# A change to a kernel

A Trainium2 kernel in raw Bass. Each change is traced through the code before it is run; then its result is given, and at the end why.

## The inputs

From the reference program:

~~~python
D_MODEL = 1024
BATCH = 1
SEQ = 512
DEPTH = 1
DEC_BATCH = 8
DEC_SEQ = 1
PAST_LEN = 1024
PAGE_SIZE = 128
MIX_WIDTH = D_MODEL
RWKV_WIDTH = MIX_WIDTH // 2
RWKV_HEAD = 64
RWKV_HEADS = RWKV_WIDTH // RWKV_HEAD
W_LORA = 64
A_LORA = 64
G_LORA = 128
RWKV_COLS = 3 * RWKV_WIDTH + W_LORA + A_LORA + G_LORA
SWA_WIDTH = MIX_WIDTH - RWKV_WIDTH
SWA_HEAD = 64
SWA_HEADS = SWA_WIDTH // SWA_HEAD
SWA_KV_HEADS = 2
KV_WIDTH = SWA_KV_HEADS * SWA_HEAD
SWA_COLS = SWA_WIDTH + 2 * KV_WIDTH
IN_COLS = RWKV_COLS + SWA_COLS
WINDOW = 128
BLOCK = 128
ROPE_THETA = 10000.0
MEM_TOKENS = 256
X_HEADS = 4
X_HEAD = 128
X_WIDTH = X_HEADS * X_HEAD
N_GROUPS = 4
EXPERTS_PER_GROUP = 8
TOP_K = 2
EXPERT_HIDDEN = 128
NORM_EPS = 1e-5
GN_EPS = 64e-5
L2_EPS = 1e-12
kernel_name = 'hymba_rwkv7_swa_sink_hmoe_step'
F32 = jnp.float32
~~~

The reference program's inputs, by name, type and shape:

~~~text
x_prompt: float32 [1, 512, 1024]
x_sample: float32 [8, 1, 1024]
mem_prompt: float32 [1, 256, 1024]
state_rwkv_shift: float32 [1, 8, 1792]
state_rwkv_wkv: float32 [1, 8, 8, 64, 64]
cache_swa_k: float32 [1, 8, 128, 2, 64]
cache_swa_v: float32 [1, 8, 128, 2, 64]
cache_mem_k: float32 [1, 8, 256, 4, 128]
cache_mem_v: float32 [1, 8, 256, 4, 128]
norm_mix: float32 [1, 1024]
w_in: float32 [1, 1024, 2560]
mu_shift: float32 [1, 1792]
w_decay0: float32 [1, 512]
w_decay_up: float32 [1, 64, 512]
a0: float32 [1, 512]
w_a_up: float32 [1, 64, 512]
w_g_up: float32 [1, 128, 512]
k_k: float32 [1, 512]
k_a: float32 [1, 512]
r_k: float32 [1, 8, 64]
ln_x_w: float32 [1, 512]
ln_x_b: float32 [1, 512]
attn_sink: float32 [1, 8]
w_out: float32 [1, 1024, 1024]
norm_cross: float32 [1, 1024]
norm_mem: float32 [1, 1024]
w_cq: float32 [1, 1024, 512]
w_ck: float32 [1, 1024, 512]
w_cv: float32 [1, 1024, 512]
w_co: float32 [1, 512, 1024]
norm_ffn: float32 [1, 1024]
w_group_router: float32 [1, 1024, 4]
b_group_router: float32 [1, 4]
w_expert_router: float32 [1, 1024, 32]
b_expert_router: float32 [1, 32]
w_exp_gate: float32 [1, 4, 8, 1024, 128]
w_exp_up: float32 [1, 4, 8, 1024, 128]
w_exp_down: float32 [1, 4, 8, 128, 1024]
norm_final: float32 [1024]
~~~

## The kernel

This version passes the check below. Parts that the changes do not touch are left out, as marked.

~~~python
from contextlib import ExitStack
import numpy as np
import concourse.bass as bass
from concourse import mybir
F32 = mybir.dt.float32
I32 = mybir.dt.int32
U32 = mybir.dt.uint32
ALU = mybir.AluOpType
ACT = mybir.ActivationFunctionType
X = mybir.AxisListType.X
P = 128
D = 1024
KD = D // P
SEQ = 512
NS = 8
NT = SEQ + NS
HALF = NT // 2
TILES = SEQ // P
H = 8
HD = 64
PAIRS = H // 2
CH = 64
NCH = SEQ // CH
RW = 14
# ... lines 25 to 34 left out
FH = 128
PAIRS_E = 2 * NT
BS = 64
# ... lines 38 to 78 left out
def bank_plan():
# ... lines 80 to 82 left out
    for what, n in FRONT_ORDER:
# ... lines 84 to 95 left out
    g += [(("tokV", t), "a") for t in range(TILES)]
    for what, t, n in RECUR_ORDER:
        if what == "level":
            for q in range(2):
                if n > 0:
                    g += [(("XM", t, q, n), "v")]
                if n < 4:
                    g += [(("MM", t, q, n), "a")]
                if n < 5:
# ... lines 105 to 116 stand in the diff
                  "vk": [(("vtok",), "a"), (("kvout",), "a")],
                  "ws": [(("s", t, e, i), "v") for e in range(2) for i in range(2)],
                  "wp": [(("pT", t, i), "a") for i in range(4)] + [(("o", t), "a")]}[what]
    g += [(("wkvT",), "a"), (("ysT",), "v")]
# ... lines 121 to 131 left out
        what, n = step
# ... lines 133 to 151 left out
def small_kernel(nc, A, O):
    plan = bank_plan()
    place = {key: n for n, (key, _) in enumerate(plan)}
# ... lines 155 to 158 left out
    with ExitStack() as ctx:
        def sem(name):
            return ctx.enter_context(nc.semaphore(name))
        arena = ctx.enter_context(nc.sbuf_tensor("arena", [P, 53166], F32))
        at = {}
# ... lines 164 to 170 left out
        ident = region("ident", P)
        bones = region("bones", P)
        maskAB = region("maskAB", 4 * P).rearrange("p (a t) -> p a t", a=4)
# ... lines 174 to 195 left out
        ring = [region(f"ring{i}", 4096) for i in range(3)]
        PR = region("PR", RW * (NT + 1)).rearrange("p (j n) -> p j n", j=RW)
        SQ = region("SQ", SW * NT).rearrange("p (j n) -> p j n", j=SW)
        B0 = region("B0", 4 * NT).rearrange("p (c n) -> p c n", c=4)
# ... lines 200 to 202 left out
        tokV = region("tokV", TILES * 512).rearrange("p (t n) -> p t n", t=TILES)
        STr = region("ST", 9 * 256)
        ST = STr.rearrange("p (s c i) -> p s c i", s=9, c=4)
        assert at["_end"] <= 53166, at["_end"]
        memT = arena[:, at["hB"]:at["hB"] + KD * MT].rearrange("p (k n) -> p k n", k=KD)
        memX = arena[:, at["hB"] + 2080:at["hB"] + 2080 + 2048].rearrange("p (t n) -> p t n", t=2)
        mkS = arena[:, at["hB"] + 2080:at["hB"] + 2080 + 1024].rearrange("p (t n) -> p t n", t=2)
        junk = arena[:, at["B0"]:at["B0"] + D]
        prow = arena[:, at["B0"] + 1100:at["B0"] + 1100 + P]
        srow = arena[:, at["B1"]:at["B1"] + RCOLS]
        sg = arena[:, at["x"]:at["x"] + 2080].rearrange("p (c n) -> p c n", c=4)
        aa = arena[:, at["x"] + 2080:at["x"] + 4160].rearrange("p (c n) -> p c n", c=4)
        reset = arena[:, at["x"] + 4160:at["x"] + 4160 + SEQ]
        tmp = [arena[:, at["x"] + 4672 + i * NT:at["x"] + 4672 + (i + 1) * NT] for i in range(9)]
        assert at["x"] + 4672 + 9 * NT <= at["_end"] and at["tokV"] == at["x"] + 5 * D
# ... lines 218 to 229 stand in the diff
        Gt = ring[2][:, 2048:2560]
        WT = ring[2][:, 2560:3072].rearrange("p (c t) -> p c t", c=4)
        Ut = ring[2][:, 3072:3584]
        yT = hB
        SS = arena[:, at["hB"] + 2080:at["hB"] + 2080 + 2048].rearrange("p (i j) -> p i j", i=32)
        Stmp = ring[0][:, 0:2048].rearrange("p (i j) -> p i j", i=32)
        sv = ring[0][:, 3072:3072 + 5 * HD].rearrange("p (a j) -> p a j", a=5)
        svv = ring[0][:, 3400:3432]
# ... lines 238 to 246 stand in the diff
        PTa = hAf[:, 1552:3600].rearrange("p (h a q) -> p h a q", h=H, a=2)
        PTc = arena[:, at["tokV"]:at["tokV"] + 1024].rearrange("p (h a q) -> p h a q", h=XH, a=2)
        kvO = hAf[:, 3600:3984]
        Sm = [ring[2][:, 2048 * i:2048 * (i + 1)] for i in range(2)]
        ropeT = lora[:, 0:HALF]
        SmW = [arena[:, at[f"B{1 - i}"]:at[f"B{1 - i}"] + 2048] for i in range(2)]
        ysq = ring[2][:, 0:4 * NT].rearrange("p (c n) -> p c n", c=4)
        ydev = B0
        gateS = hAf[:, 1552:1552 + 4 * NT].rearrange("p (c n) -> p c n", c=4)
        wrows = at["PR"] + 4 * (NT + 1)
        Kc = arena[:, wrows:wrows + 1024].rearrange("p (b n) -> p b n", b=NS)
# ... lines 258 to 334 left out
        vec_d = nc.dram_tensor("vec_d", (6, NS, 512), F32, kind="Internal").ap()
        hn_d = nc.dram_tensor("hn_d", (NT, D), F32, kind="Internal").ap()
        pair_d = nc.dram_tensor("pair_d", (PAIRS_E, D), F32, kind="Internal").ap()
        half_rows = pair_d.rearrange("n (h d) -> (n h) d", h=2)
        ys_d = nc.dram_tensor("ys_d", (NS, 512), F32, kind="Internal").ap()
# ... lines 340 to 345 stand in the diff
        s_w = [sem(f"weights_loaded{i}") for i in range(3)]
        s_sq = sem("row_norms_ready")
        s_eps = sem("eps_set")
# ... lines 349 to 364 left out
        s_bv = sem("bonus_applied")
        s_st = sem("state_ready")
        s_svd = sem("sample_vectors_out")
        s_svl = sem("sample_vectors_in")
        s_ss = sem("sample_states_done")
# ... lines 370 to 426 left out
        def reuse(pe, key):
            n = place[key]
            if n >= BANKS:
                e, k = rank[plan[n - BANKS][0]]
                pe.wait_ge(evac[e], k)
            return bank(key)
        def filled(eng, key):
            eng.wait_ge(full, place[key] + 1)
            return bank(key)
        def done(eng, key):
            e, k = rank[key]
            eng.wait_ge(evac[e], k)
# ... lines 439 to 471 left out
        def _(sp):
            c = A["c_tables"]
            sp.dma_start(ident, c[:, 0:P]).then_inc(s_par, 16)
            r = 0
            for name, n in PAR_ROWS:
                src = A[name][0]
                if name == "r_k":
                    src = src.rearrange("h d -> (h d)")
                sp.dma_start(prow[r:r + n, :], src.rearrange("(r c) -> r c", c=P)).then_inc(s_par, 16)
                r += n
            sp.dma_start(srow[0:NS, :], A["state_rwkv_shift"][0]).then_inc(s_par, 16)
            for i, name in enumerate(("norm_mix", "norm_mem", "norm_cross", "norm_ffn")):
                sp.dma_start(gains[:, i, :], A[name][0].rearrange("(p k) -> p k", k=KD)).then_inc(s_par, 16)
# ... lines 485 to 487 left out
            for i in range(3):
                key, s, src, k = loads[i]
                sp.dma_start(weights(key, k), src).then_inc(s_w[s], 16)
                if i == 0:
                    sp.dma_start(arena[:, P:at["gains"]], c[:, P:at["gains"]]).then_inc(s_const, 16)
                    sp.dma_start(memX, A["mem_prompt"][0].rearrange("(t p) n -> p t n", p=P)).then_inc(s_mem, 16)
                    sp.dma_start(lora[0:64, :], A["w_decay_up"][0]).then_inc(s_const, 16)
                    sp.dma_start(lora[64:128, :], A["w_a_up"][0]).then_inc(s_const, 16)
                    sp.dma_start(gup, A["w_g_up"][0]).then_inc(s_const, 16)
            row = A["attn_sink"]
            sp.dma_start(sinks[:, 0:H], bass.AP(row.tensor, row.offset, [[0, P], [1, H]])).then_inc(s_sink, 16)
            sp.dma_start(sinks[0:64, H:H + 1], bass.AP(row.tensor, row.offset, [[0, NS], [1, H], [1, 1]])) \
                .then_inc(s_sink, 16)
            for i in range(3, n_early):
                key, s, src, k = loads[i]
                prev = [l[0] for l in loads[:i] if l[1] == s][-1]
                sp.wait_ge(full, place[last_use[prev]] + 1)
                sp.dma_start(weights(key, k), src).then_inc(s_w[s], 16)
# ... lines 506 to 520 left out
            sp.dma_start(vec_d.rearrange("a b n -> b a n"), svt6).then_inc(s_svd, 16)
            sp.wait_ge(s_svd, 16)
            for a in range(5):
                src = vec_d[a].rearrange("b (h j) -> (b h) j", j=HD)
                src = bass.AP(src.tensor, src.offset, [[HD, NS * H], [0, 2], [1, HD]])
                sp.dma_start(sv[:, a, :], src).then_inc(s_svl, 16)
            sp.dma_start(svv, vec_d[5].rearrange("b (q i) -> (b q) i", i=32)).then_inc(s_svl, 16)
            sp.wait_ge(s_ss, 1)
            sp.dma_start(O["sample_wkv"][0].rearrange("b h (u i) j -> (b h u) (i j)", u=2),
                         SS.rearrange("p i j -> p (i j)")).then_inc(s_sso, 16)
# ... lines 531 to 539 stand in the diff
            done(sp, ("kvout",))
            sp.dma_start(O["prompt_swa_k"][0, 0].rearrange("p h d -> p (h d)"), kvO[:, 0:P]).then_inc(s_kvw, 16)
            sp.dma_start(O["prompt_swa_v"][0, 0].rearrange("p h d -> p (h d)"), vtok[:, 3, :]).then_inc(s_kvw, 16)
            for i, kv in enumerate("kv"):
# ... lines 544 to 546 left out
            for kv, dst in (("k", Kc), ("v", Vc)):
                for lo, hi in ((0, 112), (112, P - 1)):
                    sp.dma_start(dst[lo:hi, :, :],
                                 A[f"cache_swa_{kv}"][0, :, lo + 1:hi + 1].rearrange("b p h d -> p b (h d)")) \
# ... lines 551 to 556 left out
            sp.dma_start(O["prompt_wkv"][0, 0].rearrange("h i j -> i h j"),
                         wkvO.rearrange("i (h j) -> i h j", h=H)).then_inc(s_wkvo, 16)
            done(sp, ("ysT",))
            for i in (n_early + 1, n_early):
                key, s, src, k = loads[i]
                if i == n_early + 1:
                    sp.wait_ge(s_wkvo, 16)
                sp.dma_start(weights(key, k), src).then_inc(s_w[s], 16)
            def memory_load(kv, b, dst, signal):
                src = A[f"cache_mem_{kv}"][0, b]
                sp.dma_start(dst, src.rearrange("(a p) h d -> p a (h d)", p=P)).then_inc(signal, 16)
# ... lines 568 to 570 left out
            for i in range(n_early + 2, n_early + 4):
                key, s, src, k = loads[i]
                if key == ("w_co",):
                    sp.wait_ge(full, place[("wo", 4, 1)] + 1)
                sp.dma_start(weights(key, k), src).then_inc(s_w[s], 16)
            sp.wait_ge(full, place[("q", 3, 1)] + 1)
# ... lines 577 to 592 left out
            for t in range(T5):
                R = tile_rows(t)
                sp.wait_ge(s_xn2, 6 + t)
                sp.dma_start(hn_d[t * P:t * P + R, :], xn[t % 2][0:R, :]).then_inc(s_hn[t % 2], 16)
            sp.wait_ge(full, place[("wc", 4, 1)] + 1)
# ... lines 598 to 603 left out
            sp.wait_ge(full, place[("xT3", 4, 1)] + 1)
# ... lines 605 to 623 left out
            for t in range(T5):
                R = tile_rows(t)
                sp.dma_start(ydt[t][0:R, :, :], prow_d[t * P:t * P + R]).then_inc(s_yl[t], 16)
            for t in range(T5):
                R = tile_rows(t)
                sp.wait_ge(s_res, t + 1)
                dst = O["y_prompt"][0, t * P:(t + 1) * P, :] if t < TILES else O["y_sample"][:, 0, :]
                sp.dma_start(dst, x[0:R, t, :]).then_inc(s_out, 16)
# ... lines 632 to 637 stand in the diff
            for n in range(NCH):
                cols = slice(n * CH, (n + 1) * CH)
                inv = small[:, 8:40].rearrange("p (c n) -> p c n", c=4)[:, :, n:n + 1].to_broadcast([P, 4, CH])
                pool.tensor_tensor(Bt[:, :, cols], B1[:, :, cols], inv, ALU.mult).then_inc(s_tilde, 1)
                pool.tensor_tensor(Kt[:, :, cols], PR[:, 4:8, 1 + n * CH:1 + (n + 1) * CH], inv, ALU.mult) \
# ... lines 643 to 657 left out
            tt(SS, SS, Stmp, ALU.add).then_inc(s_ss, 1)
# ... lines 659 to 696 left out
        def _(pe):
            last = [None]
            def mm(out, lhsT, rhs, start=True, stop=True):
                last[0] = pe.matmul(out, lhsT, rhs, start=start, stop=stop, skip_group_check=True)
            def tr(out, in_):
                n = in_.shape[0]
                last[0] = pe.transpose(out, in_, ident[0:n, 0:n])
            def close():
                last[0].then_inc(full, 1)
            pe.wait_ge(s_par, 16 * 14)
# ... lines 707 to 713 left out
            for t in range(TILES + 1):
                R = tile_rows(t)
# ... lines 716 to 742 left out
            def lora_products():
                pe.wait_ge(s_const, 64)
# ... lines 745 to 798 left out
            for i in range(6):
                o = reuse(pe, ("svec", i))
                for c in range(4):
                    src = (B0[:, c, SEQ:NT], B1[:, c, SEQ:NT], PR[:, 4 + c, 1 + SEQ:1 + NT], wS[:, c, :],
                           PR[:, c, 1 + SEQ:1 + NT], PR[:, 8 + c, 1 + SEQ:1 + NT])[i]
                    tr(o[0:NS, c * P:(c + 1) * P], src)
                close()
            for t in range(TILES):
                o = reuse(pe, ("tokV", t))
                for c in range(4):
                    tr(o[:, c * P:(c + 1) * P], PR[:, 8 + c, 1 + t * P:1 + (t + 1) * P])
                close()
            def by_token(t, _):
                for i, src in enumerate((B0, B1, PR[:, 4:8, :])):
                    o = reuse(pe, ("tok", t, i))
                    off = 1 if i == 2 else 0
# ... lines 815 to 844 stand in the diff
                            done(pe, ("MM", t, q, k - 1))
                        if k == 1:
# ... lines 847 to 924 stand in the diff
                close()
            def rotated_key(i, s):
                for key, a in (("rka", 1), ("rkb", 3)):
# ... lines 928 to 930 left out
            def window_values(*_):
                o = reuse(pe, ("vtok",))
                for t in range(TILES):
                    tr(o[:, t * P:(t + 1) * P], SQ[:, 5, t * P:(t + 1) * P])
# ... lines 935 to 972 left out
            steps = {"rq": rotated_query, "rk": rotated_key, "vk": window_values, "ws": window_scores,
                     "wp": window_outputs, "sample": lambda *_: None,
                     "tok": by_token, "AB": chunk_products, "N0": first_N, "level": level, "fin": last_products,
                     "U": updates, "S": state, "Y": outputs}
# ... lines 977 to 980 left out
            for c in range(4):
                tr(o[0:64, c * P:(c + 1) * P], ST[:, 8, c, :])
            close()
            pe.wait_ge(s_ysl, 16)
            o = reuse(pe, ("ysT",))
            for c in range(4):
# ... lines 987 to 993 stand in the diff
                    mm(o[:, 0:HALF], bones, yT[:, c, s * HALF:(s + 1) * HALF])
                    close()
            for c in range(4):
                for s in range(2):
                    o = reuse(pe, ("gate", c, s))
                    mm(o[:, 0:HALF], gup[:, c * P:(c + 1) * P], PR[:, 13, 1 + s * HALF:1 + (s + 1) * HALF])
# ... lines 1000 to 1029 left out
            def output_share(t, n, chunks, start):
                R = tile_rows(t)
# ... lines 1032 to 1064 left out
            def rows_transposed(key, first, t):
                R = tile_rows(t)
# ... lines 1067 to 1154 left out
            def cross_output(t):
                R = tile_rows(t)
# ... lines 1157 to 1185 left out
            for t in range(T5):
                R = tile_rows(t)
# ... lines 1188 to 1213 left out
            def gate_up_products(b):
                w = we[b % NW]
                for k in range(KD):
                    for g in range(2):
                        lo = k * FH + BS * g
# ... lines 1219 to 1222 left out
            def activation_transposed():
                for g in range(2):
                    rows = slice(BS * g, BS * g + BS)
# ... lines 1226 to 1275 left out
        def _(act):
# ... lines 1277 to 1282 left out
            for t in range(TILES + 1):
                R = tile_rows(t)
# ... lines 1285 to 1311 left out
            for what, n in FRONT_ORDER:
                if what == "proj":
                    from_psum([("proj", n, s) for s in range(2)], projected)
                elif what == "lora_in":
                    act.wait_ge(s_mix, 2)
                    link(act.activation(PR[0:64, 12, 1:1 + NT], PR[0:64, 12, 1:1 + NT], ACT.Tanh))
                    act.activation(PR[:, 13, 1:1 + NT], PR[:, 13, 1:1 + NT], ACT.Sigmoid).then_inc(s_act, 1)
# ... lines 1319 to 1334 left out
            for i in range(4):
                o = filled(act, ("shift_out", i))
                n = min(4, RW - 4 * i) * P
                act.copy(shiftO[:, i * 512:i * 512 + n], o[0:9, 0:n]).then_inc(evac["a"], 1)
            for i in range(6):
                o = filled(act, ("svec", i))
                act.copy(svt6[:, i, :], o[0:NS, :]).then_inc(evac["a"], 1)
            act.wait_ge(s_shout, 32)
            for t in range(TILES):
                o = filled(act, ("tokV", t))
                act.copy(tokV[:, t, :], o[:, :]).then_inc(evac["a"], 1)
# ... lines 1346 to 1356 left out
            for what, t, n in RECUR_ORDER:
                if what == "vk":
                    o = filled(act, ("vtok",))
                    act.copy(vtok, o[:, :].rearrange("p (t n) -> p t n", t=4)).then_inc(evac["a"], 1)
                    o = filled(act, ("kvout",))
                    link(act.copy(kvO[:, 0:P], o[:, 0:P]))
                    act.copy(kvO[0:NS, P:3 * P], o[0:NS, P:3 * P]).then_inc(evac["a"], 1)
                elif what == "ws":
                    exps(t, P, H, P if t == 0 else 2 * P, True)
                elif what == "wp":
                    na = 1 if t == 0 else 2
                    for i in range(4):
                        o = filled(act, ("pT", t, i))
                        act.copy(PTa[:, 2 * i:2 * i + 2, 0:na, :],
# ... lines 1371 to 1375 left out
                    act.copy(yT[:, 4:8, t * P:(t + 1) * P], o[:, :].rearrange("p (c q) -> p c q", c=4)) \
                        .then_inc(evac["a"], 1)
                elif what == "tok":
# ... lines 1379 to 1405 stand in the diff
            act.wait_ge(s_newkv, 32)
            for c in range(4):
                for s in range(2):
                    o = filled(act, ("gate", c, s))
                    act.copy(gateS[:, c, s * HALF:(s + 1) * HALF], o[:, 0:HALF]).then_inc(evac["a"], 1)
            for c in range(4):
                for s in range(2):
                    o = filled(act, ("var", c, s))
                    act.activation(ydev[:, c, s * HALF:(s + 1) * HALF], o[:, 0:HALF], ACT.Sqrt, scale=1.0 / HD,
# ... lines 1415 to 1420 left out
            def row_norm(key, t):
                R = tile_rows(t)
# ... lines 1423 to 1428 left out
            for h in range(XH):
                for s in range(2):
                    o = filled(act, ("q", h, s))
                    act.copy(qT[:, h, s * HALF:(s + 1) * HALF], o[:, 0:HALF]).then_inc(evac["a"], 1)
            for what, n in CROSS_ORDER:
# ... lines 1434 to 1452 left out
                elif what == "qrow":
                    o = filled(act, ("qrow",))
                    act.copy(qrow, o[0:NS, :]).then_inc(evac["a"], 1)
            for step in WC_ORDER:
                if step == "csT":
                    exps(9, 32, 1, MT, False)
                elif step == "co":
                    for i in (0, 1):
                        o = filled(act, ("co", i))
                        act.copy(coS[i], o[:, :]).then_inc(evac["a"], 1)
# ... lines 1463 to 1469 left out
            for b in range(NE):
# ... lines 1471 to 1473 left out
                act.copy(actT, bA[:, 0:BS]).then_inc(s_aa, 1)
# ... lines 1475 to 1477 left out
                act.copy(yb[b % NB3], bY[b % 2][:, :]).then_inc(s_ay, 1)
            beyond = act.value_load(eidI[0:1, OVER:OVER + 1], min_val=0, max_val=OVER)
            with act.If(beyond > 0):
                act.wait_ge(s_ys[0], 16 * (NE // NB3))
                with act.Fori(0, OVER) as n:
# ... lines 1483 to 1485 left out
                    act.copy(actT, bA[:, 0:BS]).then_inc(s_oA, 1)
                    act.wait_ge(s_oP, n * 4 + 4)
                    act.copy(yb[0], bY[0][:, :]).then_inc(s_oA, 1)
            with act.Else():
                act.wait_ge(s_pY, NE)
            for t in range(T5):
                R = tile_rows(t)
# ... lines 1493 to 1497 left out
        def _(dve):
# ... lines 1499 to 1511 left out
            def first_rows(t):
                R = tile_rows(t) if t < 5 else P
                rows = x[0:R, t, :] if t < 5 else memX[:, t - 5, :]
# ... lines 1515 to 1517 left out
                ts(rows, rows, ms, None, ALU.mult).then_inc(s_xn, 1)
            def first_gained(t):
                R = tile_rows(t)
# ... lines 1521 to 1566 left out
            def after_sums(c):
# ... lines 1568 to 1574 left out
                for s in range(2):
                    o = filled(dve, ("bonus", c, s))
                    dve.tensor_copy(yT[:, c, s * HALF:(s + 1) * HALF], o[:, 0:HALF]).then_inc(evac["v"], 1)
# ... lines 1578 to 1604 left out
            for c in range(4):
                V_ = PR[:, 8 + c, 1:1 + NT]
                tt(V_, V_, yT[:, c, :], ALU.mult).then_inc(s_bv, 1)
            dve.memset(ST[:, 0, :, :], 0.0).then_inc(s_vz, 1)
# ... lines 1609 to 1618 left out
            def normalise(n, rows, heads, W, sink):
# ... lines 1620 to 1629 left out
                tt(sm, sm, sums.unsqueeze(2).to_broadcast([rows, heads, W]), ALU.mult).then_inc(s_prob, 1)
            def window_tile(t):
# ... lines 1632 to 1634 left out
                for e in range(2):
                    for i in range(2):
                        o = filled(dve, ("s", t, e, i))
                        stt(sm[:, 4 * i + e:4 * i + e + 3:2, 0:W], o[:, 0:2 * W].rearrange("p (n s) -> p n s", n=2),
                            HD ** -0.5, band, ALU.mult, ALU.add).then_inc(evac["v"], 1)
                done(dve, ("s", t, 1, 1))
                softmax(t, P, H, W, sinks[:, 0:H])
            for what, t, n in RECUR_ORDER:
                hs = slice(n * HALF, (n + 1) * HALF)
# ... lines 1644 to 1646 left out
                elif what == "sample":
                    dve.wait_ge(s_ss, 1)
                    link(tt(Stmp, SS, sv[:, 4, :].unsqueeze(1).to_broadcast([P, 32, HD]), ALU.mult))
                    dve.tensor_reduce(sy, Stmp, X, ALU.add).then_inc(s_ss, 1)
                elif what == "rq":
                    o = filled(dve, ("rq", t, n))
                    tt(ropeT, o[:, 0:HALF], sinT[:, hs], ALU.mult).then_inc(evac["v"], 1)
# ... lines 1654 to 1656 left out
                elif what == "rk":
                    o = filled(dve, ("rka", t, n))
                    tt(RK[t][:, hs], o[:, 0:HALF], cosT[:, hs], ALU.mult).then_inc(evac["v"], 1)
                    o = filled(dve, ("rkb", t, n))
                    tt(ropeT, o[:, 0:HALF], sinT[:, hs], ALU.mult).then_inc(evac["v"], 1)
                    done(dve, ("rkb", t, n))
                    link(tt(RK[t][:, hs], RK[t][:, hs], ropeT, ALU.add))
                elif what == "vk":
                    dve.memset(small[:, 43:44], 0.0).then_inc(s_rope, 1)
                    dve.wait_ge(s_sink, 32)
                elif what == "ws":
                    window_tile(t)
# ... lines 1669 to 1690 stand in the diff
                    for q in range(2):
# ... lines 1692 to 1702 stand in the diff
                        o = filled(dve, (key, t))
                        dve.tensor_copy(dst, o[:, :]).then_inc(evac["v"], 1)
                    done(dve, ("G", t))
                elif what == "U":
                    tk, m = 64 * n, 2 * t + n
                    if m > 0:
                        done(dve, ("S", m // 2 if m % 2 else m // 2 - 1, (m + 1) % 2))
                    link(tt(ST[:, m + 1, :, :], ST[:, m, :, :],
                            PC[:, :, m:m + 1].to_broadcast([P, 4, HD]), ALU.mult))
# ... lines 1712 to 1725 left out
            for c in range(4):
                for s in range(2):
                    o = filled(dve, ("mean", c, s))
                    hs = slice(s * HALF, (s + 1) * HALF)
# ... lines 1730 to 1732 left out
                tt(ysq[:, c, :], yT[:, c, :], yT[:, c, :], ALU.mult).then_inc(s_yc, 1)
# ... lines 1734 to 1749 left out
            ts(SmW[0][0:64, 0:P], o[0:64, 0:P], HD ** -0.5, None, ALU.mult).then_inc(evac["v"], 1)
# ... lines 1751 to 1764 left out
            def residual(key, first, gi, hkey, t):
                R = tile_rows(t)
# ... lines 1767 to 1786 left out
            def gained(hkey, t, gi):
                R = tile_rows(t)
# ... lines 1789 to 1818 left out
            for step in WC_ORDER:
# ... lines 1820 to 1828 left out
                elif step == "coT":
                    for i in (0, 1):
                        o = filled(dve, ("coT", i))
                        for h in range(XH):
                            lo = h * P + 16 * i + h
# ... lines 1834 to 1841 left out
            for t in range(T5):
                R = tile_rows(t)
# ... lines 1844 to 1909 left out
            tt(in_row, in_row, pair_no1.unsqueeze(2).to_broadcast([P, J, BS]), ALU.mult).then_inc(s_slot, 1)
# ... lines 1911 to 1948 left out
            def combined(t):
                R = tile_rows(t)
# ... lines 1951 to 1954 left out
            def final_rows(t):
                R = tile_rows(t)
# ... lines 1957 to 1976 left out
def tables():
    i = np.arange(P)
    ident = np.eye(P, dtype=np.float32)
# ... lines 1980 to 2001 left out
def kernel(**inputs):
# ... lines 2003 to 2006 left out
    for name in _INS:
        a = np.ascontiguousarray(inputs[name])
        arrays[f"in_{name}"] = a
        A[name] = nc.dram_tensor(f"in_{name}", a.shape, mybir.dt.from_np(a.dtype), kind="ExternalInput").ap()
    c = tables()
    arrays["in_tables"] = c
    A["c_tables"] = nc.dram_tensor("in_tables", c.shape, F32, kind="ExternalInput").ap()
# ... lines 2014 to 2018 left out
~~~

## The check

Each version is built for the chip and then run in the instruction-level simulator with its race detector on. The run must end, and the outputs must be finite and agree with the reference within bounds. A version can fail by a data race, a semaphore race, a deadlock, NaN or inf, wrong values, a read of memory that it has not written, or a refusal by the build. The simulator fills memory that was never written with NaN and refuses most reads of bytes that still belong to an earlier tile. The race detector takes semaphore waits and drains, with what follows from them, as order. Queue order serves between TensorE's matmuls and transposes, except in the row-tile case below; on another engine it does not order a compute instruction's write after an earlier compute instruction's read, whatever the distance. It also counts as data races, when nothing orders them, two engines on one PSUM bank and 32-partition quadrant, reads included; two matmuls from different row tiles of one tiling mode into one bank and quadrant; and two Pool instructions in which different Q7 cores both read or both write the same 16 partitions, the cores being counted from each operand's start partition. A wait on an engine's compute instruction covers its earlier compute instructions. Most reads of SBUF or PSUM bytes last written under another tensor's name are refused, padding included.

## Change 1, to the kernel above

~~~diff
--- before.py
+++ after.py
@@ -105,12 +105,12 @@
                     g += [(("NN", t, q, n), "v" if n % 2 else "a")]
         else:
             g += {"tok": [(("tok", t, i), "a") for i in range(3)],
-                  "AB": [(("AB", t, h), "v") for h in range(4 * n, 4 * n + 4)],
-                  "N0": [(("N0", t, q), "a") for q in range(2)],
-                  "fin": [(("akv", t), "v"), (("G", t), "v"), (("WT", t), "a")],
+                  "AB": [(("AB", t, n, e), "v") for e in range(2)],
+                  "N0": [(("N0", t, e), "v") for e in range(2)],
+                  "fin": [(("akv", t), "v"), (("G", t), "v"), (("WT", t, 0), "a"), (("WT", t, 1), "a")],
                   "U": [(("U", t, n, 0), "v"), (("U", t, n, 1), "v")],
                   "S": [(("S", t, n), "v")],
-                  "Y": [(("Y", t), "a")],
+                  "Y": [(("Y", t, u), "a") for u in range(2)],
                   "sample": [],
                   "rq": [(("rq", t, n), "v")],
                   "rk": [(("rka", t, n), "v"), (("rkb", t, n), "v")],
@@ -218,12 +218,13 @@
         sq, csum, tail, diffs = tmp[0:2], tmp[2:4], tmp[4:6], tmp[6:8]
         Bt = hA[:, 0:4, :]
         Kt = hA[:, 4:8, :]
-        Xi = arena[:, at["x"]:at["x"] + 1024].rearrange("p (h t) -> p h t", h=H)
-        Mi = [arena[:, at["x"] + 1024 * (1 + i):at["x"] + 1024 * (2 + i)].rearrange("p (h t) -> p h t", h=H)
-              for i in range(2)]
-        Ni = [arena[:, at["x"] + 1024 * (3 + i):at["x"] + 1024 * (4 + i)].rearrange("p (h t) -> p h t", h=H)
-              for i in range(2)]
-        ABs = [ring[1 - i].rearrange("p (h a t) -> p h a t", h=H, a=4) for i in range(2)]
+        Xi, *MN = [arena[:, at["x"] + 512 * i:at["x"] + 512 * (i + 1)].rearrange("p (h t) -> p h t", h=H)
+                   for i in range(5)]
+        Mi, Ni = MN[0:2], MN[2:4]
+        ABs = [ring[1][:, 2048 * i:2048 * (i + 1)].rearrange("p (h a t) -> p h a t", h=H, a=4) for i in range(2)]
+        chunk_mask = maskAB[:, :, CH:P]
+        below = maskAB[:, 0, 0:CH]
+        chunk_ident = maskAB[:, 2, 0:CH]
         tokXs = [[ring[2][:, 0:512], ring[2][:, 512:1024], ring[2][:, 1024:1536]],
                  [ring[2][:, 0:512], ring[2][:, 3584:4096], PR[:, 12, 0:512]]]
         akv = ring[2][:, 1536:2048]
@@ -238,9 +239,9 @@
         ssa = ring[0][:, 3432:3464]
         sy = ring[0][:, 3464:3496]
         svt6 = ring[0][0:NS, 0:3072].rearrange("p (a n) -> p a n", a=6)
-        ysr = ring[1][0:NS, 512:1024]
+        ysr = ring[0][0:NS, 2560:3072]
         shiftO = arena[0:9, at["tokV"]:at["tokV"] + RCOLS]
-        wkvO = ring[1][0:64, 0:512]
+        wkvO = ring[0][0:64, 2048:2560]
         RK = [hA.rearrange("p k n -> p (k n)")[:, i * NT:(i + 1) * NT] for i in range(2)]
         hAf = arena[:, at["hA"]:at["hA"] + KD * NT]
         vtok = hAf[:, 1040:1552].rearrange("p (t n) -> p t n", t=4)
@@ -340,6 +341,7 @@
         full = sem("psum_full")
         evac = {"v": sem("emptied_by_vector"), "a": sem("emptied_by_scalar")}
         s_const = sem("constants_loaded")
+        s_mask = sem("chunk_masks_ready")
         s_par = sem("params_loaded")
         s_x = [sem(f"x_loaded{t}") for t in range(5)]
         s_mem = sem("mem_loaded")
@@ -531,9 +533,9 @@
             sp.wait_ge(s_ss, 2)
             sp.dma_start(ys_d.rearrange("b (q i) -> (b q) i", i=32), sy).then_inc(s_svd, 16)
             sp.wait_ge(s_svd, 32)
-            sp.wait_ge(full, place[("Y", 2)] + 1)
+            sp.wait_ge(full, place[("Y", 2, 1)] + 1)
             sp.dma_start(ysr, ys_d).then_inc(s_ysl, 16)
-            sp.wait_ge(full, place[("WT", 3)] + 1)
+            sp.wait_ge(full, place[("WT", 3, 1)] + 1)
             for t in range(TILES):
                 sp.dma_start(x[:, t, :], A["x_prompt"][0, t * P:(t + 1) * P, :]).then_inc(s_xr[t], 16)
             sp.dma_start(x[0:NS, 4, :], A["x_sample"][:, 0, :]).then_inc(s_xr[4], 16)
@@ -632,6 +634,15 @@
             sp.wait_ge(s_out, 16 * (2 + T5))
         @block.gpsimd
         def _(pool):
+            pool.wait_ge(s_const, 64)
+            pool.wait_ge(s_par, 16 * 14)
+            pool.tensor_copy(maskAB[CH:P, :, 0:CH], maskAB[CH:P, :, CH:P]).then_inc(s_mask, 1)
+            pool.wait_ge(s_mask, 1)
+            pool.tensor_copy(maskAB[:, 0:4:2, CH:P], maskAB[:, 1:4:2, 0:CH]).then_inc(s_mask, 1)
+            pool.tensor_copy(maskAB[:, 1:4:2, CH:P], maskAB[:, 0:4:2, 0:CH]).then_inc(s_mask, 1)
+            pool.wait_ge(s_mask, 3)
+            pool.tensor_scalar(below, maskAB[:, 1, 0:CH], -1.0, 1.0, ALU.mult, ALU.add).then_inc(s_mask, 1)
+            pool.tensor_tensor(chunk_ident, ident[:, 0:CH], ident[:, CH:P], ALU.add).then_inc(s_mask, 1)
             pool.wait_ge(s_inv, 1)
             pool.wait_ge(s_prep, 4)
             pool.wait_ge(full, place[("proj", 19, 1)] + 1)
@@ -815,30 +826,49 @@
                     for c in range(4):
                         tr(o[:, c * P:(c + 1) * P], src[:, c, off + t * P:off + (t + 1) * P])
                     close()
+            def receptance_and_key(c, b, lo):
+                r0 = at["PR"] + c * (NT + 1) + 1 + lo
+                gap = at["B0"] + c * NT + lo - r0
+                return arena[b:b + 64, r0:r0 + 2 * gap].rearrange("p (a s) -> p a s", a=2)[:, :, 0:CH]
             def chunk_products(t, half):
-                lo, hi = t * P, (t + 1) * P
                 pe.wait_ge(s_tilde, 4 * (t + 1))
-                for h in range(4 * half, 4 * half + 4):
-                    c, b = h // 2, 64 * (h % 2)
-                    o = reuse(pe, ("AB", t, h))
+                o = [reuse(pe, ("AB", t, half, e)) for e in range(2)]
+                for cc in range(2):
+                    c = 2 * half + cc
                     for i, src in enumerate((Bt, Kt)):
-                        mm(o[:, i * 256:i * 256 + P], src[b:b + 64, c, lo:hi], B0[b:b + 64, c, lo:hi])
-                        mm(o[:, i * 256 + P:i * 256 + 256], src[b:b + 64, c, lo:hi], PR[b:b + 64, c, 1 + lo:1 + hi])
-                    close()
+                        for e in range(2):
+                            for u in range(2):
+                                b, lo = 64 * e, t * P + CH * u
+                                cols = slice(cc * 256 + i * P, cc * 256 + i * P + P)
+                                mm(o[e][CH * u:CH * u + CH, cols].rearrange("p (a s) -> p a s", a=2),
+                                   src[b:b + 64, c, lo:lo + CH], receptance_and_key(c, b, lo))
+                                if cc == 1 and i == 1 and u == 1:
+                                    close()
             def first_N(t, _):
-                for q in range(2):
-                    o = reuse(pe, ("N0", t, q))
-                    for h in range(4 * q, 4 * q + 4):
-                        done(pe, ("AB", t, h))
-                        tr(o[:, (h % 4) * P:(h % 4 + 1) * P], ABs[t % 2][:, h, 0, :])
-                    close()
+                o = [reuse(pe, ("N0", t, e)) for e in range(2)]
+                for c in range(4):
+                    for e in range(2):
+                        for u in range(2):
+                            b, lo = 64 * e, t * P + CH * u
+                            mm(o[e][CH * u:CH * u + CH, c * CH:(c + 1) * CH], B0[b:b + 64, c, lo:lo + CH],
+                               Bt[b:b + 64, c, lo:lo + CH])
+                        if c == 3:
+                            close()
+            def by_chunk(o, lhs, rhs, hs):
+                for n, h in enumerate(hs):
+                    for u in range(2):
+                        rows = slice(CH * u, CH * u + CH)
+                        mm(o[rows, n * CH:(n + 1) * CH], lhs(h)[rows, :], rhs(h)[rows, :])
+                close()
             def level(t, k):
                 def M(h):
-                    return ABs[t % 2][:, h, 0, :] if k == 0 else Mi[k % 2][:, h, :]
+                    return ABs[t % 2][:, h, 1, :] if k == 0 else Mi[k % 2][:, h, :]
+                def N(h):
+                    return Ni[k % 2][:, h, :]
                 for q in range(2):
                     hs = range(4 * q, 4 * q + 4)
                     if k == 0:
-                        done(pe, ("N0", t, q))
+                        done(pe, ("N0", t, 1))
                     else:
                         done(pe, ("NN", t, q, k - 1))
                         if k < 5:
@@ -847,78 +877,77 @@
                             pe.wait_ge(s_st, 2 * t + q + 1)
                         else:
                             done(pe, ("XM", t, q, k - 1))
-                        o = reuse(pe, ("XM", t, q, k))
-                        for h in hs:
-                            mm(o[:, (h % 4) * P:(h % 4 + 1) * P], Ni[k % 2][:, h, :], Xi[:, h, :])
-                        close()
+                        by_chunk(reuse(pe, ("XM", t, q, k)), N, lambda h: Xi[:, h, :], hs)
                     if k < 4:
-                        o = reuse(pe, ("MM", t, q, k))
-                        for h in hs:
-                            mm(o[:, (h % 4) * P:(h % 4 + 1) * P], Ni[k % 2][:, h, :], M(h))
-                        close()
+                        by_chunk(reuse(pe, ("MM", t, q, k)), N, M, hs)
                     if k < 5:
-                        o = reuse(pe, ("NN", t, q, k))
-                        for h in hs:
-                            mm(o[:, (h % 4) * P:(h % 4 + 1) * P], M(h), Ni[k % 2][:, h, :])
-                        close()
+                        by_chunk(reuse(pe, ("NN", t, q, k)), M, N, hs)
             def last_products(t, _):
-                o = reuse(pe, ("akv", t))
                 done(pe, ("tokV", t))
-                for h in range(H):
-                    mm(o[:, h * HD:(h + 1) * HD], ABs[t % 2][:, h, 2, :], tokV[:, t, h * HD:(h + 1) * HD])
-                close()
+                by_chunk(reuse(pe, ("akv", t)), lambda h: ABs[t % 2][:, h, 3, :],
+                         lambda h: tokV[:, t, h * HD:(h + 1) * HD], range(H))
                 done(pe, ("akv", t))
                 done(pe, ("XM", t, 1, 5))
-                o = reuse(pe, ("G", t))
-                for h in range(H):
-                    mm(o[:, h * HD:(h + 1) * HD], Xi[:, h, :], akv[:, h * HD:(h + 1) * HD])
-                close()
-                o = reuse(pe, ("WT", t))
+                by_chunk(reuse(pe, ("G", t)), lambda h: Xi[:, h, :], lambda h: akv[:, h * HD:(h + 1) * HD], range(H))
                 done(pe, ("tok", t, 0))
-                for h in range(H):
-                    c, b = h // 2, 64 * (h % 2)
-                    mm(o[b:b + 64, c * P:(c + 1) * P], tokXs[0][0][:, h * HD:(h + 1) * HD], Xi[:, h, :])
-                close()
+                o = [reuse(pe, ("WT", t, u)) for u in range(2)]
+                for c in range(4):
+                    for u in range(2):
+                        rows = slice(CH * u, CH * u + CH)
+                        for e in range(2):
+                            h = 2 * c + e
+                            mm(o[u][64 * e:64 * e + 64, c * CH:(c + 1) * CH], tokXs[0][0][rows, h * HD:(h + 1) * HD],
+                               Xi[rows, h, :])
+                        if c == 3:
+                            close()
             def updates(t, u):
                 tk, n = 64 * u, 2 * t + u
-                done(pe, ("WT", t))
+                done(pe, ("WT", t, 1))
                 if n == 0:
                     pe.wait_ge(s_vz, 1)
                 elif u == 0:
                     done(pe, ("S", t - 1, 1))
                 else:
                     done(pe, ("S", t, 0))
-                for e in range(2):
-                    o = reuse(pe, ("U", t, u, e))
-                    b = 64 * e
-                    for c in range(4):
-                        mm(o[tk:tk + 64, c * HD:(c + 1) * HD], WT[b:b + 64, c, tk:tk + 64], ST[b:b + 64, n, c, :])
-                    close()
+                o = [reuse(pe, ("U", t, u, e)) for e in range(2)]
+                for c in range(4):
+                    for e in range(2):
+                        b = 64 * e
+                        mm(o[e][tk:tk + 64, c * HD:(c + 1) * HD], WT[b:b + 64, c, tk:tk + 64], ST[b:b + 64, n, c, :])
+                        if c == 3:
+                            close()
             def state(t, u):
                 tk = 64 * u
                 done(pe, ("tok", t, 2))
                 done(pe, ("U", t, u, 1))
                 o = reuse(pe, ("S", t, u))
-                for h in range(H):
-                    c, b = h // 2, 64 * (h % 2)
-                    hc = slice(h * HD, (h + 1) * HD)
-                    so = o[b:b + 64, c * HD:(c + 1) * HD]
-                    mm(so, tokXs[t % 2][2][tk:tk + 64, hc], tokV[tk:tk + 64, t, hc], True, False)
-                    mm(so, tokXs[t % 2][1][tk:tk + 64, hc], Ut[tk:tk + 64, hc], False, True)
+                for c in range(4):
+                    for i, rhs in ((2, tokV[:, t, :]), (1, Ut)):
+                        for e in range(2):
+                            hc = slice((2 * c + e) * HD, (2 * c + e + 1) * HD)
+                            mm(o[64 * e:64 * e + 64, c * HD:(c + 1) * HD], tokXs[t % 2][i][tk:tk + 64, hc],
+                               rhs[tk:tk + 64, hc], i == 2, i == 1)
                 close()
             def outputs(t, _):
                 lo = 1 + t * P
-                o = reuse(pe, ("Y", t))
-                for h in range(H):
-                    c, b = h // 2, 64 * (h % 2)
-                    hc = slice(h * HD, (h + 1) * HD)
-                    yo = o[b:b + 64, c * P:(c + 1) * P]
-                    mm(yo, tokV[:, t, hc], ABs[t % 2][:, h, 3, :], c == 0, False)
-                    mm(yo, Ut[:, hc], ABs[t % 2][:, h, 1, :], False, False)
+                o = [reuse(pe, ("Y", t, u)) for u in range(2)]
+                for c in range(4):
+                    for lhs, a in ((tokV[:, t, :], 2), (Ut, 0)):
+                        for u in range(2):
+                            rows = slice(CH * u, CH * u + CH)
+                            for e in range(2):
+                                h = 2 * c + e
+                                mm(o[u][64 * e:64 * e + 64, c * CH:(c + 1) * CH], lhs[rows, h * HD:(h + 1) * HD],
+                                   ABs[t % 2][rows, h, a, :], c == 0 and a == 2, False)
+                mm(o[0][:, 256:257], ident, ident[:, 0:1], False, True)
+                for c in range(4):
                     for u in range(2):
-                        mm(o[b:b + 64, c * P + 64 * u:c * P + 64 * u + 64], ST[b:b + 64, 2 * t + u, c, :],
-                           PR[b:b + 64, c, lo + 64 * u:lo + 64 * u + 64], False, True)
-                close()
+                        for e in range(2):
+                            b = 64 * e
+                            mm(o[u][b:b + 64, c * CH:(c + 1) * CH], ST[b:b + 64, 2 * t + u, c, :],
+                               PR[b:b + 64, c, lo + CH * u:lo + CH * u + CH], False, True)
+                        if c == 3:
+                            close()
             def rotated_query(c, s):
                 o = reuse(pe, ("rq", c, s))
                 mm(o[:, 0:HALF], sel[:, 0, :], SQ[:, c, s * HALF:(s + 1) * HALF])
@@ -987,7 +1016,7 @@
                 tr(o[:, c * NS:(c + 1) * NS], ysr[:, c * P:(c + 1) * P])
             close()
             done(pe, ("ysT",))
-            done(pe, ("Y", 3))
+            done(pe, ("Y", 3, 1))
             for c in range(4):
                 for s in range(2):
                     o = reuse(pe, ("mean", c, s))
@@ -1379,27 +1408,26 @@
                     for i in range(3):
                         o = filled(act, ("tok", t, i))
                         act.copy(tokXs[t % 2][i], o[:, :]).then_inc(evac["a"], 1)
-                elif what == "N0":
-                    for q in range(2):
-                        o = filled(act, ("N0", t, q))
-                        act.copy(Ni[0][:, 4 * q:4 * q + 4, :], o[:, :].rearrange("p (h t) -> p h t", h=4)) \
-                            .then_inc(evac["a"], 1)
                 elif what == "level":
                     for q in range(2):
                         for key, dst in (("MM", Mi), ("NN", Ni)):
                             if (key, t, q, n) in rank and rank[(key, t, q, n)][0] == "a":
                                 o = filled(act, (key, t, q, n))
                                 act.copy(dst[(n + 1) % 2][:, 4 * q:4 * q + 4, :],
-                                         o[:, :].rearrange("p (h t) -> p h t", h=4)).then_inc(evac["a"], 1)
+                                         o[:, 0:256].rearrange("p (h t) -> p h t", h=4)).then_inc(evac["a"], 1)
                 elif what == "fin":
-                    o = filled(act, ("WT", t))
-                    act.copy(WT, o[:, :].rearrange("p (c t) -> p c t", c=4)).then_inc(evac["a"], 1)
+                    for u in range(2):
+                        o = filled(act, ("WT", t, u))
+                        act.copy(WT[:, :, CH * u:CH * u + CH], o[:, 0:256].rearrange("p (c t) -> p c t", c=4)) \
+                            .then_inc(evac["a"], 1)
                 elif what == "Y":
-                    o = filled(act, ("Y", t))
-                    if t == 0:
-                        act.wait_ge(s_bv, 4)
-                    act.copy(yT[:, 0:4, t * P:(t + 1) * P], o[:, :].rearrange("p (c t) -> p c t", c=4)) \
-                        .then_inc(evac["a"], 1)
+                    for u in range(2):
+                        o = filled(act, ("Y", t, u))
+                        if t == 0:
+                            act.wait_ge(s_bv, 4)
+                        lo = t * P + CH * u
+                        act.copy(yT[:, 0:4, lo:lo + CH], o[:, 0:256].rearrange("p (c t) -> p c t", c=4)) \
+                            .then_inc(evac["a"], 1)
             o = filled(act, ("wkvT",))
             act.copy(wkvO, o[0:64, :]).then_inc(evac["a"], 1)
             act.wait_ge(s_kvw, 32)
@@ -1669,22 +1697,25 @@
                 elif what == "wp":
                     normalise(t, P, H, P if t == 0 else 2 * P, sinks)
                 elif what == "AB":
-                    if t == 1 and n == 0:
-                        dve.wait_ge(s_ss, 2)
-                        dve.wait_ge(s_svd, 32)
-                    for h in range(4 * n, 4 * n + 4):
-                        o = filled(dve, ("AB", t, h))
-                        tt(ABs[t % 2][:, h, :, :], o[:, :].rearrange("p (a t) -> p a t", a=4), maskAB, ALU.mult) \
-                            .then_inc(evac["v"], 1)
+                    if t == 0 and n == 0:
+                        dve.wait_ge(s_mask, 5)
+                    for e in range(2):
+                        o = filled(dve, ("AB", t, n, e))
+                        tt(ABs[t % 2][:, 4 * n + e:4 * n + e + 3:2, :, :],
+                           o[:, :].rearrange("p (h a t) -> p h a t", h=2, a=4),
+                           chunk_mask.unsqueeze(1).to_broadcast([P, 2, 4, CH]), ALU.mult).then_inc(evac["v"], 1)
                 elif what == "N0":
+                    for e in range(2):
+                        o = filled(dve, ("N0", t, e))
+                        tt(Ni[0][:, e:H:2, :], o[:, 0:256].rearrange("p (h t) -> p h t", h=4),
+                           below.unsqueeze(1).to_broadcast([P, 4, CH]), ALU.mult).then_inc(evac["v"], 1)
                     for q in range(2):
-                        for h in range(4 * q, 4 * q + 4):
-                            done(dve, ("AB", t, h))
+                        done(dve, ("AB", t, 1, 1))
                         if t > 0:
                             done(dve, ("G", t - 1))
-                            done(dve, ("WT", t - 1))
-                        idb = ident.unsqueeze(1).to_broadcast([P, 4, P])
-                        tt(Xi[:, 4 * q:4 * q + 4, :], ABs[t % 2][:, 4 * q:4 * q + 4, 0, :], idb, ALU.add) \
+                            done(dve, ("WT", t - 1, 1))
+                        idb = chunk_ident.unsqueeze(1).to_broadcast([P, 4, CH])
+                        tt(Xi[:, 4 * q:4 * q + 4, :], ABs[t % 2][:, 4 * q:4 * q + 4, 1, :], idb, ALU.add) \
                             .then_inc(s_st, 1)
                     dve.wait_ge(s_st, 2 * t + 2)
                 elif what == "level":
@@ -1692,11 +1723,11 @@
                         qs = slice(4 * q, 4 * q + 4)
                         if n > 0:
                             o = filled(dve, ("XM", t, q, n))
-                            tt(Xi[:, qs, :], Xi[:, qs, :], o[:, :].rearrange("p (h t) -> p h t", h=4), ALU.add) \
+                            tt(Xi[:, qs, :], Xi[:, qs, :], o[:, 0:256].rearrange("p (h t) -> p h t", h=4), ALU.add) \
                                 .then_inc(evac["v"], 1)
                         if n < 5 and rank[("NN", t, q, n)][0] == "v":
                             o = filled(dve, ("NN", t, q, n))
-                            dve.tensor_copy(Ni[(n + 1) % 2][:, qs, :], o[:, :].rearrange("p (h t) -> p h t", h=4)) \
+                            dve.tensor_copy(Ni[(n + 1) % 2][:, qs, :], o[:, 0:256].rearrange("p (h t) -> p h t", h=4)) \
                                 .then_inc(evac["v"], 1)
                 elif what == "fin":
                     for key, dst in (("akv", akv), ("G", Gt)):
~~~

### Trace

1. Hunks in order.
- Bank plan: `AB` becomes (t,n,e), `N0` becomes (t,e) emptied by Vector, `WT` and `Y` become two banks each.
- Layout: Xi, Mi, Ni shrink to 512 words each. Both ABs move into ring[1]. Names `chunk_mask`, `below` and `chunk_ident` lie over maskAB. ysr and wkvO move to ring[0].
- Semaphore `s_mask` is new. SP waits on ("Y",2,1) and ("WT",3,1).
- Pool gets five mask instructions.
- TensorE: chunk products, first_N, levels, last products and outputs become 64-row products, and updates and state are reordered.
- Scalar and Vector evacuations change, and Vector loses its waits on s_ss 2 and s_svd 32.

2. Space. Xi, M0, M1, N0, N1 take 5*512 = 2560 words of x, formerly 5120. Each ABs is 8*4*64 = 2048 words, so two fill ring[1] exactly at 4096. ring[0] holds Stmp 0:2048, wkvO 2048:2560, ysr 2560:3072 and sv from 3072, with no overlap among these. svt6, rows 0:8 of 0:3072, does overlap wkvO and ysr.

3. Is svt6 still being read then? SP waits `s_svd, 16` after its DMA, before the sample vector loads. ysr is loaded after `sp.wait_ge(s_svd, 32)`. wkvO is written by Scalar after `wkvT`, which needs state 8 from Vector. Vector's "sample" step waits `s_ss, 1`, which follows those loads. Closed by that chain.

4. Removed waits. They kept ABs[1] from overwriting Stmp and sy in ring[0]. ABs[1] is now ring[1][2048:4096], so neither is touched. The later weight loads follow `s_svd` 32 on SP, `done(sp, ("ysT",))`, and `s_wkvo` before the first load of the pair (n_early+1, n_early). Any guard on yT[:,4:8] over SS is in left-out lines.

5. Mask building. s_const 64 covers the four printed constant DMAs and s_par 16*14 covers ident. Copy 1 starts at partition 64 and copies 2 and 3 at 0, so different Q7 cores touch partitions 64 to 127. `pool.wait_ge(s_mask, 1)` stands between; the Trainium skill's GPSIMD page asks for exactly such a completion wait. Copy 2 puts slots 1,3 into 0,2 and copy 3 puts slots 0,2 into 1,3. They read columns 0:64 and write 64:128. `below` and `chunk_ident` overwrite slots 0 and 2 in columns 0:64 only after the wait for 3. Each wait needs every increment up to its count (1, then 3, then 5), so no alternative increment can meet it. Vector waits for 5 before its first use.

6. Mask meaning. Old slots: Bt·B0, Bt·PR, Kt·B0, Kt·PR. The new operand reads PR first, giving Bt·PR, Bt·B0, Kt·PR, Kt·B0; the masks come as old 1,0,3,2, which matches. Consumers: M uses a=1 (old 0), akv a=3 (old 2), Y uses 2 with tokV (old 3) and 0 with Ut (old 1). All agree. `below` = 1 minus the inclusive mask, that is row > column, which is the transposed strict mask if the table is 0/1 and block diagonal. The table body is left out.

7. `receptance_and_key`: r0 is PR + c*521 + 1 + lo; adding gap gives B0 + c*520 + lo. With PR 14*521 = 7294 and SQ 6*520 = 3120 ahead of B0, gap is about 10413-c. The slice end at c=3, lo=448 is near B0 + 12,418. After B0 come B1 2080 and x, tokV, ST to about 9472 beyond x: B0 + 13,632 at least. It is in bounds, and only 64 words of each part are used.

8. Row tiles. The PSUM page of the Trainium skill says two row tiles of one mode must not meet in one bank and quadrant.
- AB and N0: bank e takes only row tile e.
- by_chunk: row tile u writes only partitions 64u.
- WT: bank u takes row tile u. U: bank e takes tile e.
- S: one row tile per bank.
- Y: first part, bank u takes tile u in all quadrants; second part, tile e writes both banks. For o[1], partitions 0:64, tile 1 then tile 0. Is this ordered? Between them stands `mm(o[0][:, 256:257], ident, ident[:, 0:1], False, True)`, a 128-row product occupying every row tile, so queue order runs from both 64-row tiles into it and out again. It closes the conflict for both banks.

9. Written bits. In Y the start is only at c=0, a=2, once per u and e, clearing bank × quadrants; later columns find clear bits and overwrite, then accumulate. Column 256 is also clear and never read. In S, each c starts with i=2 and accumulates i=1 before the next start in those quadrants. AB, N0 and levels never accumulate across starts.

10. Close order. AB closes e=0 at cc=1,i=1,u=1, then e=1. N0 closes at c=3 per e, WT and Y at c=3 per u, U per e. All match the plan. No closed bank receives a later product. Opening two banks waits for earlier entries n-8 only, so no cycle.

11. Evacuation. AB, n=1,e=1: slice 5:8:2 gives heads 5,7, that is c=2,3 with e=1. N0: e:8:2 is four heads against 256 columns. Levels read 0:256, all written. WT[:, :, 64u:64u+64] matches `WT[b:b+64, c, tk:tk+64]`. Each instruction has one PSUM input.

12. N0 dependencies. Vector writes Ni[0] after N0 is full, hence after the previous tile's TensorE reads. Level 0 waits `done(pe, ("N0", t, 1))`, which also covers the earlier AB evacuations. Xi still waits G(t-1) and WT(t-1,1). x loads wait WT(3,1), the last reader of Xi.

13. New read: first_N reads B0 and Bt, where it once read ABs. RK lies over hA 0:1040, which is Bt. Could "rk" come between AB(3) and N0(3)? If it stood earlier in RECUR_ORDER, Bt would be spoiled; if later, `filled(dve, ("rka", t, n))` follows N0 on TensorE and protects it. SmW[1] over B0 has the same question. RECUR_ORDER is left out, and no printed line shows the bad placement.

14. Weighing. No printed line gives a fault. The riskiest access is the Y bank changing row tiles, closed by the full-array product; next is first_N's late read of Bt and B0, resting on the unseen order. The forecast is a pass.

Verdict before the run: it passes the check (chance of passing: 77 in 100).

### Result

The version failed with a data race.

~~~text
PsumBankConflict: PSUM bank conflict (core 0): PE WRITE(bank6) and the earlier PE WRITE(bank6) both use PSUM bank 6, partitions 64-95, and nothing orders them: the earlier instruction is PE instruction #1067 and engine PE is only synchronized with PE instructions through #989. PSUM collision: two Tensor Engine matmuls from different row tiles (stationary operands at SBUF partitions 0 and 64, tiling mode 64x64) write the same PSUM bank quadrant (partitions 64-127 and 64-127) without ordering. The PE array runs different row tiles of one tiling mode concurrently; on trn2 this is NRT error 1004 (PSUM_COLLISION) at 4 or more fp32 columns per matmul and silently wrong sums at 1-2 columns.
Prior Instruction I-2078 :  PE Matmult out=[dt.float32@bank6_set+32960:[[512, 64], [1, 64]]] in=[dt.float32@arena_set+20718:[[53166, 64], [1, 64]], dt.float32@arena_set+26542:[[53166, 64], [1, 64]]] start_tensor_calc=False stop_tensor_calc=False tile_size=(64, 64) tile_position=(0, 64) 
Current Instruction I-2083 :  PE Matmult out=[dt.float32@bank6_set+32768:[[512, 64], [1, 64]]] in=[dt.float32@arena_set+3429743:[[53166, 64], [1, 64]], dt.float32@arena_set+3451484:[[53166, 64], [1, 64]]] start_tensor_calc=False stop_tensor_calc=True tile_size=(64, 64) tile_position=(64, 64) 
~~~

## Trying a fix

The earlier write lands at 32960 = 64*512 + 192: `o[0]`, e=1, c=3. Its operands at 20718 and 26542 differ by 5824, as the head 7 slices of `ABs[0]` and `Ut` do, on rows 0:64. The later write lands at 32768: the same bank and partitions, c=0, from `ST` and `PR` rows 64:128. The change splits the first products by u and keeps the state products split by e, so both banks change row tile. Only `mm(o[0][:, 256:257], ident, ident[:, 0:1], False, True)` stands between, and queue order past it is no order between row tiles; the last known completion is #989. A repair can make TensorE wait for the first part's completion. One wait at this boundary serves both banks. The other printed products of the change keep one row tile per bank and quadrant.

~~~diff
--- before.py
+++ after.py
@@ -343,4 +343,5 @@
         s_const = sem("constants_loaded")
         s_mask = sem("chunk_masks_ready")
+        s_yrow = sem("output_row_tiles_done")
         s_par = sem("params_loaded")
         s_x = [sem(f"x_loaded{t}") for t in range(5)]
@@ -940,5 +941,6 @@
                                 mm(o[u][64 * e:64 * e + 64, c * CH:(c + 1) * CH], lhs[rows, h * HD:(h + 1) * HD],
                                    ABs[t % 2][rows, h, a, :], c == 0 and a == 2, False)
-                mm(o[0][:, 256:257], ident, ident[:, 0:1], False, True)
+                last[0].then_inc(s_yrow, 1)
+                pe.wait_ge(s_yrow, t + 1)
                 for c in range(4):
                     for u in range(2):
~~~

The last token product of each tile raises `s_yrow` on completion, and that wait covers every earlier TensorE instruction, so both banks are free before the row tile changes. `outputs` runs once per tile, giving counts 1 to 4, and each next increment follows the previous wait. That product carries no `full` increment, and column 256 was never read. The new risks are one more semaphore and a later fault still hidden, chiefly in the left-out order of `rk` against `first_N`. Chance of passing: 85 in 100.

The patched version passed the check.

The run confirms that a semaphore wait between the two halves of `outputs` clears the reported conflict; the patched version was not run on a chip. The patch cures the fault by waiting for completion. It adds one wait at that boundary, once per tile, and takes out the change's full-array product, whose column 256 is not read. That removal was not tested apart from the wait. No other printed place needs mending.

## Why change 1 failed

The deciding rule comes from the check: TensorE queue order serves except across different row tiles of one tiling mode in one bank and quadrant, and a product placed between two of them adds only more queue order. Before the change the first part contracted over all 128 rows, and the `ST` products sent row tile b only to partitions b:b+64, so no quadrant met two row tiles of one mode.

Chip: the PSUM page and the message call such overlap real harm (error 1004). Whether the full-array product would keep the two apart on silicon was not run, so the example does not settle it.

The trace in hindsight. Step 8 went wrong. It saw that the second part sends tile e into both banks and named the mirror case (`o[1]`, partitions 0:64, tile 1 then tile 0), then closed both with "a 128-row product occupying every row tile, so queue order runs from both 64-row tiles into it and out again". That chain of queue order was assumed. The PSUM page says software must synchronise different row tiles on one bank.

Listing the waits between `c == 0 and a == 2, False)` and the `ST[b:b + 64, 2 * t + u, c, :]` product would have shown none.

Step 14 repeats the false closure. Step 7's width of 6 for SQ was unprinted, but the message's offsets agree with it: `PR` at 27118 and `ST` at 48860 lie 21742 words apart, which is 7294 + 3120 + 2080 + 2080 + 5120 + 2048.

To carry over. When a change splits full-height matmuls into 64-row tiles, list for each PSUM bank and quadrant which row tiles write it; where two of one tiling mode do, look for a semaphore wait or a drain that orders them, and do not accept a full-array matmul in the queue as that order.
